# A change to a kernel

A Trainium2 kernel in raw Bass. Each change is traced through the code before it is run; then its result is given, and at the end why.

## The inputs

From the reference program:

~~~python
D_MODEL = 1024
BATCH = 1
SEQ = 512
DEPTH = 2
N_MIXERS = 4
D_FF = 2816
NORM_EPS = 1e-6
N_SUBLAYERS = 3
N_ADA = 3 * N_SUBLAYERS
POOL_WINDOWS = (2, 4, 8, 16)
POOL_GROUP = D_MODEL // len(POOL_WINDOWS)
POOL_MAX_W = max(POOL_WINDOWS)
FOX_HEADS = 16
FOX_HEAD_DIM = D_MODEL // FOX_HEADS
FOX_BLOCK = 128
S5_GROUP = 16
S5_GROUPS = D_MODEL // S5_GROUP
S5_STATE = 64
S5_DT_MIN = 1e-3
S5_DT_MAX = 1e-1
CONV_WIDTH = 3
LAYERS_PER_MIXER = tuple(len(range(m, DEPTH, N_MIXERS)) for m in range(N_MIXERS))
HEAD_DIM = 64
A_HEADS = 8
B_HEADS = 4
DILATED_CONFIGS = ((128, 1), (512, 4), (2048, 16))
MAX_WINDOW = 2048
Q_BLOCK = 128
A_WIDTH = A_HEADS * HEAD_DIM
B_QK_WIDTH = B_HEADS * 2 * HEAD_DIM
B_V_WIDTH = B_HEADS * 2 * HEAD_DIM
ATTN_IN = 3 * A_WIDTH + 2 * B_QK_WIDTH + B_V_WIDTH
ATTN_OUT = A_WIDTH + B_V_WIDTH
ATTN_SPLITS = (A_WIDTH, 2 * A_WIDTH, 3 * A_WIDTH, 3 * A_WIDTH + B_QK_WIDTH, 3 * A_WIDTH + 2 * B_QK_WIDTH)
LRU_WIDTH = D_MODEL
LRU_BLOCKS = 8
def setup_inputs(seed=0):
    out = dict(first_inputs(seed))
    for name, value in second_inputs(seed + 1).items():
        if name != "x":
            out[name + "_2"] = value
    return out
def setup_inputs(seed=0):
    import zlib
    import numpy as np
    out = dict(_drawn_inputs(seed))
    spreads = {}
    factors = {'norm_g': 3.893,
     'pool_scale': 3.228,
     'fox_q_gain': 8.0,
     'fox_k_gain': 8.0,
     'attn_norm_2': 3.626,
     'a_q_norm_2': 32.708,
     'a_k_norm_2': 40.372,
     'b_q_norm_2': 7.292,
     'b_k_norm_2': 7.352,
     'b_sub_norm_2': 157.857,
     'b_lam_q1_2': 32.448,
     'b_lam_k1_2': 200.0,
     'rec_norm_2': 20.439,
     'rec_conv_b_2': 13.783,
     'rec_gate_a_b_2': 58.646,
     'rec_gate_x_b_2': 57.278,
     'ffn_norm_2': 18.45,
     'ffn_conv_b_2': 31.924}
    for name, (base, spread) in spreads.items():
        noise = np.random.default_rng([zlib.crc32(name.encode()), seed]).standard_normal(out[name].shape)
        drawn = base * np.exp(spread * noise) if base else spread * noise
        out[name] = __import__('jax').numpy.asarray(drawn.astype(out[name].dtype))
    for name, factor in factors.items():
        out[name] = (out[name] * factor).astype(out[name].dtype)
    return out
~~~

## The kernel

This version passes the check below. Parts that the changes do not touch are left out, as marked.

~~~python
from contextlib import ExitStack
import numpy as np
import concourse.bass as bass
from concourse import mybir
F32, F32R, BF16, I32 = mybir.dt.float32, mybir.dt.float32r, mybir.dt.bfloat16, mybir.dt.int32
ALU = mybir.AluOpType
ACT = mybir.ActivationFunctionType
S, D, KT = 512, 1024, 8
DFF, FFN2 = 2816, 3072
NSUB = 6
ADA = 3 * D
EPS = 1e-6
RING = 4
HEADS, HD = 16, 64
MASKED = -1e30
RSQRT_SEED = float(0x5F3759DF)
SEG = [0, 128, 384, 768, 1280]
QORDER = (0, 2, 1, 3)
SUM_SLOT, LAST_SLOT = 3, 2
POOL_ORDER = (4, 5, 6, 7, 0, 1, 2, 3)
PIECE = 768
NPIECE = ADA // PIECE
LOG1P = [1 / 3, 1 / 5, 1 / 7, 1 / 9, 1 / 11, 1 / 13, 1 / 15]
_COLS = [("c", KT), ("adab", NSUB * 24), ("ng", NSUB * KT), ("pscale", KT), ("attn_norm", KT), ("rec_norm", KT),
# ... lines 25 to 27 left out
COL, NCOL = {}, 0
# ... lines 29 to 83 left out
    for st, after in zip(plan, plan[1:] + [None]):
        st["next"] = after if after is not None and after["kind"] == "norm" else None
    return plan, at["c"]
def chunks_to(nt, t):
    return ((t + 1) * nt + 7) // 8
def build(nc, A, out, upto=None):
    plan, NCH = make_plan(upto)
    ctx = ExitStack()
    with ctx:
        def sb(name, shape, dt=F32, at=None):
            return (at or ctx).enter_context(nc.sbuf_tensor(name, shape, dt))
        def sem(name):
            return ctx.enter_context(nc.semaphore(name))
# ... lines 97 to 99 left out
        X = sb("X", [128, KT, S])
        HH = sb("HH", [128, KT, S], F32R)
        HL = sb("HL", [128, KT, S], F32R)
        with ExitStack() as hidden:
            AH = sb("AH", [128, 12, S], F32R, hidden)
            AL = sb("AL", [128, 12, S], F32R, hidden)
# ... lines 106 to 108 left out
        with ExitStack() as temps:
            WK = sb("WK", [128, 4, S], F32, temps)
            SG = sb("SG", [128, 2, S], F32, temps)
            PR = sb("PR", [128, 2, S], F32, temps)
            HT = sb("HT", [128, 2, S], F32, temps)
            sb("spare", [128, 1280], F32, temps)
        SP_ = sb("SP_", [128, 2, 1280])
        PTS = sb("PTS", [128, 10, 128])
        TB = sb("TB", [128, 2, 1280])
# ... lines 118 to 130 left out
        NM = sb("NM", [128, 2, 4])
        Z = sb("Z", [128, 4, 4])
        rz = sb("rz", [128, 2, 4])
        QB = arena[:, 0:4096].rearrange("p (k t) -> p k t", k=KT)
        KB = arena[:, 4096:8192].rearrange("p (k t) -> p k t", k=KT)
        VB = arena[:, 8192:12288].rearrange("p (k c) -> p k c", k=4)
        XIN = QB.rearrange("p k t -> p (k t)").rearrange("p (a c) -> p a c", a=4)
        ADA0 = arena[:, 4096:12288].rearrange("p (a c) -> p a c", a=4)
        OT = acc[:, 0, 0:1024].rearrange("p (s q w) -> p s q w", s=2, q=4)
        OTMP = acc[:, 0, 1024:1536].rearrange("p (q w) -> p q w", q=4)
        LPAD = S + 16
        PADS = arena[:, 0:8 * LPAD].rearrange("p (k t) -> p k t", k=KT)
        SUMS = [arena[:, (8 + 2 * i) * LPAD:(10 + 2 * i) * LPAD].rearrange("p (k t) -> p k t", k=2) for i in range(5)]
        def window_sums(engine_add, pair, bufs):
            src, lo, sh, i = PADS[:, 2 * pair:2 * pair + 2, :], 0, 1, 0
            while sh < 2 << pair:
                dst = SUMS[bufs[i % len(bufs)]]
                lo += sh
                engine_add(dst[:, :, lo:LPAD], src[:, :, lo:LPAD], src[:, :, lo - sh:LPAD - sh])
                src, sh, i = dst, sh * 2, i + 1
            return src
        acc_tiles = acc[:, :, :].rearrange("p a c -> p (a c)").rearrange("p (k t) -> p k t", k=12)
        spare_tiles = piece[:, :, :].rearrange("p a c -> p (a c)").rearrange("p (k t) -> p k t", k=3)
        def lru_r(t):
            o = (4096 if t < 4 else 10240) + 512 * (t % 4)
            return arena[:, o:o + 512]
        def lru_i(t):
            return acc_tiles[:, t, :]
        def lru_t(t):
            return (SG if t % 4 < 2 else PR)[:, t % 2, :]
        def lru_a(t):
            return spare_tiles[:, t % 2, :]
        lru_x = spare_tiles[:, 2, :]
        def gelu_at(i):
            return acc_tiles[:, 8:12, :] if i == 0 else WK[:, :, :]
        PS = [ctx.enter_context(nc.psum_tensor(f"PS{i}", [128, 4, 512], F32)) for i in range(2)]
        def attend_bank(b, g):
            return PS[(g + b // 4) % 2][:, b % 4, :]
        negcum = nc.dram_tensor("negcum", (HEADS, S), F32, kind="Internal").ap()
        raw_full = [sem(f"raw_full{r}") for r in range(RING)]
        hi_done, lo_done, chunk_used, bank_free = sem("hi_done"), sem("lo_done"), sem("chunk_used"), sem("bank_free")
        par_in, x_in, const_done, mean_ready, seed_ready = (sem("par_in"), sem("x_in"), sem("const_done"), sem("mean_ready"),
                                                         sem("seed_ready"))
# ... lines 174 to 183 left out
        qk_square, qk_stat, qk_var, qk_root, qk_done, v_half = (sem("qk_square"), sem("qk_stat"), sem("qk_var"),
                                                        sem("qk_root"), sem("qk_done"), sem("v_half"))
        f_neg, f_exp, cum_done, cum_out = sem("f_neg"), sem("f_exp"), sem("cum_done"), sem("cum_out")
        bias_in = [sem("bias_in0"), sem("bias_in1")]
        score_done, s_ready, p_ready, tr_done, pt_act, pt_vec = (sem("score_done"), sem("s_ready"), sem("p_ready"),
                                                                 sem("tr_done"), sem("pt_act"), sem("pt_vec"))
        pv_done, pv_read, sub_normed, o_turned, o_hi, o_ready = (sem("pv_done"), sem("pv_read"), sem("sub_normed"), sem("o_turned"), sem("o_hi"),
                                                    sem("o_ready"))
        lam_dot, lam_exp, sp_neg, sp_exp = sem("lam_dot"), sem("lam_exp"), sem("sp_neg"), sem("sp_exp")
        pad_done, pool_out, tree_step, tree_done = sem("pad_done"), sem("pool_out"), sem("tree_step"), sem("tree_done")
        rc_base, rc_tap, rc_hi, rc_ready, gelu_done = (sem("rc_base"), sem("rc_tap"), sem("rc_hi"), sem("rc_ready"),
                                                       sem("gelu_done"))
        rc_conv, gates_done, tanh_done, exp_done, t_read = (sem("rc_conv"), sem("gates_done"), sem("tanh_done"),
                                                            sem("exp_done"), sem("t_read"))
        root_done, ix_done, y_prod, y_done, y_hi = (sem("root_done"), sem("ix_done"), sem("y_prod"),
                                                    sem("y_done"), sem("y_hi"))
        gelu_ready = sem("gelu_ready")
        out_rows, out_done = sem("out_rows"), sem("out_done")
        def P(name, i=0, n=1):
            c = COL[name] + i
            return par[:, c:c + n]
        def attn_scales(fox):
            return [0, 0, 1, 1] if fox else [2, 3, 4, 5]
        def qk_dst(fox, i):
            if fox:
                return (QB if i < 2 else KB)[:, 4 * (i % 2):4 * (i % 2) + 4, :]
            return (QB if i % 2 == 0 else KB)[:, 4 * (i // 2):4 * (i // 2) + 4, :]
        block = ctx.enter_context(nc.Block())
        @block.sync
        def _(sp):
            sp.dma_start(par[:, :], A["params"]).then_inc(par_in, 16)
            sp.dma_start(ident[:, :], A["ident"]).then_inc(par_in, 16)
            sp.dma_start(maskf[:, :], A["mask"]).then_inc(par_in, 16)
            sp.dma_start(bones[:, :], A["bones"]).then_inc(par_in, 16)
            sp.dma_start(XIN, A["x"].rearrange("b (a p) c -> p (b a) c", p=128)).then_inc(x_in, 16)
            def load(c, slot):
                sp.dma_start(raw[:, slot, :], A["stream"][c, :, :]).then_inc(raw_full[slot], 16)
            for k in range(KT):
                if k >= 4:
                    sp.wait_ge(ada0_step, k - 3)
                sp.dma_start(ADA0[:, k % 4, :], A["ada_w"][0, k * 128:(k + 1) * 128, 0:2 * D]).then_inc(ada0_in[k % 4], 16)
                if k in (4, 5) and k - 4 < NCH:
                    load(k - 4, k - 4)
            for c in range(2, min(RING, NCH)):
                load(c, c)
            rounds = NCH // RING
            if rounds > 1:
                with sp.Fori(1, rounds) as i:
                    for r in range(RING):
                        sp.wait_ge(lo_done, i * RING + (r + 1 - RING))
                        load(i * RING + r, r)
            for c in range(max(rounds, 1) * RING, NCH):
                sp.wait_ge(lo_done, c + 1 - RING)
                load(c, c % RING)
            for a in range(4):
                sp.wait_ge(out_rows, a + 1)
                sp.dma_start(out[0, a * 128:(a + 1) * 128, :], XIN[:, a, :]).then_inc(out_done, 16)
            sp.wait_ge(out_done, 64)
        @block.gpsimd
        def _(pl):
# ... lines 244 to 251 left out
            def load_piece(m):
                if m >= 2:
                    pl.wait_ge(pool_step, 2 * (m - 1))
                s, k, c, n = pieces[m]
                layer, sub = s // 3, s % 3
                pl.dma_start(piece[:, m % 2, 0:n], A["ada_w"][layer, k * 128:(k + 1) * 128, sub * ADA + c:sub * ADA + c + n])\
                    .then_inc(piece_in[m % 2], 16)
# ... lines 259 to 277 left out
                    def add(dst, a, b):
                        pl.tensor_tensor(dst, a, b, ALU.add).then_inc(tree_step, 1)
                        at["tree"] += 1
                        pl.wait_ge(tree_step, at["tree"])
# ... lines 282 to 285 left out
            for st in plan:
# ... lines 287 to 303 left out
                if st["kind"] == "rec":
                    for t in range(KT):
# ... lines 306 to 308 left out
                        pl.tensor_tensor(lru_x, AH[:, t, :].bitcast(F32), AL[:, t, :].bitcast(F32), ALU.add)\
                            .then_inc(ix_done, 1)
                        pl.wait_ge(gates_done, 2 * t + 2)
                        pl.wait_ge(ix_done, 2 * t + 1)
                        pl.tensor_tensor(lru_i(t), lru_i(t), lru_x, ALU.mult).then_inc(ix_done, 1)
        @block.scalar
        def _(act):
            at = dict(split=0)
            F = nc.scalar.activation
            def split(c, dc=0):
                r = c % RING
                act.wait_ge(raw_full[r], dc * 4 + 16 * (c // RING + 1))
                if c >= RING:
                    act.wait_ge(chunk_used, dc + (c + 1 - RING))
                F(wh[:, r, :], raw[:, r, :], ACT.Copy).then_inc(hi_done, 1)
            def split_until(n):
                while at["split"] < min(n, NCH):
                    split(at["split"])
                    at["split"] += 1
            def split_loop(n, dc):
                for c in range(at["split"], at["split"] + n):
                    split(c, dc)
# ... lines 331 to 338 left out
            def square(nm, k):
                n = nm["n"]
                if k % 4 < 3:
                    act.wait_ge(x_ready, nm["x"] - 6 + (k // 4) * 3 + k % 4 + 1)
                else:
                    act.wait_ge(bank_free, nm["g"] - 1 + k // 4)
                if 3 <= k <= 6:
                    act.wait_ge(sq_added, 6 * n + k - 2)
                slot = SUM_SLOT if k == 0 else LAST_SLOT if k == 7 else (k - 1) % 2
                F(WK[:, slot, :], X[:, k, :], ACT.Square).then_inc(sq_ready, 1)
            def tilewise_tail(st, c, nt):
                nm = st["next"]
                for t in range(4):
                    split_until(c + chunks_to(nt, t) + RING - 1)
                    if nm:
                        for k in (range(4) if t == 0 else ()):
                            square(nm, k)
                        square(nm, 4 + t)
                if not nm:
                    split_until(c + nt // 2 + RING)
            def head_exp(a, i):
                for m, qt in enumerate(QORDER):
                    act.wait_ge(s_ready, 4 * a + m + 1)
                    if m == 0 and i >= 4:
                        act.wait_ge(pv_read, a - 3)
                    seg = SP_[:, a % 2, SEG[qt]:SEG[qt + 1]]
                    F(seg, seg, ACT.Exp, bias=NM[:, a % 2, qt:qt + 1], scale=-1.0,
                      accum_out=Z[:, a % 4, qt:qt + 1]).then_inc(p_ready, 1)
            def hidden_group(st, e, g, c_end, cv, j, dt, it):
                act.wait_ge(chunk_used, c_end + it * 8)
                if st["conv"] is None:
                    F(SG[:, :, :], PS[g % 2][:, 0:2, :], ACT.Silu).then_inc(gate_act, 1)
# ... lines 371 to 387 left out
            for st in plan:
# ... lines 389 to 443 left out
                elif kind == "attproj":
# ... lines 445 to 450 left out
                    for i in range(4):
                        c_end = c + 4
                        split_until(c_end + RING)
                        act.wait_ge(chunk_used, c_end)
                        dst = qk_dst(st["fox"], i)
                        q = st["q"] + i
# ... lines 457 to 473 left out
                    split_until(c + 8 + RING - 1)
                    act.wait_ge(chunk_used, c + 8)
                    F(VB[:, 2:4, 512:1024], PS[(g + 1) % 2][:, 2:4, :], ACT.Copy).then_inc(v_half, 1)
                    split_until(c + 8 + RING)
# ... lines 478 to 493 left out
                elif kind == "rec":
                    c0, g0 = c, g
                    def rec_base(t):
                        col = COL["recconv"] + t * 5
                        F(WK[:, t % 4, :], PS[(g0 + t // 4) % 2][:, t % 4, :], ACT.Identity, bias=par[:, col + 4:col + 5],
                          scale=par[:, col + 3:col + 4]).then_inc(rc_base, 1)
                    def rec_hi(t):
                        act.wait_ge(rc_conv, t + 1)
                        F(AH[:, t, :], WK[:, t % 4, :], ACT.Copy).then_inc(rc_hi, 1)
                    split_until(c + 4 + RING)
                    act.wait_ge(chunk_used, c + 4)
                    for t in range(4):
                        rec_base(t)
                    for t in range(4):
                        rec_hi(t)
                    for t in range(4, KT):
                        split_until(c + 4 + (t - 3) + RING - 1)
                        act.wait_ge(chunk_used, c + 4 + (t - 3))
                        act.wait_ge(rc_ready, t - 3)
                        rec_base(t)
                        rec_hi(t)
                    g += 2
                    for h in range(2):
                        cg, tiles = c0 + 8 + 5 * h, range(4 * h, 4 * h + 4)
                        for i in range(2):
                            split_until(cg + RING + i)
                            act.wait_ge(chunk_used, cg + 1)
                            for t in tiles[2 * i:2 * i + 2]:
                                b = 2 * (t % 2)
                                F(lru_r(t), PS[g % 2][:, b, :], ACT.Sigmoid, bias=P("gbias", 2 * t)).then_inc(gates_done, 1)
                                F(lru_i(t), PS[g % 2][:, b + 1, :], ACT.Sigmoid, bias=P("gbias", 2 * t + 1))\
                                    .then_inc(gates_done, 1)
                            act.wait_ge(gates_done, 8 * h + 4 * (i + 1))
                            act.sem_inc(bank_free, 1)
                            g += 1
                        for t in tiles:
                            if h == 1:
                                act.wait_ge(y_done, t - 3)
                            F(lru_t(t), lru_r(t), ACT.Tanh, scale=sp4[:, 7, t:t + 1]).then_inc(tanh_done, 1)
                        split_until(cg + 1 + RING + 1)
                        for t in tiles:
                            act.wait_ge(tanh_done, t + 1)
                            F(lru_r(t), lru_r(t), ACT.Exp, scale=sp4[:, 5, t:t + 1]).then_inc(exp_done, 1)
                        for t in tiles:
                            split_until(cg + 1 + RING + 1 + t % 4 // 2)
                            act.wait_ge(t_read, t + 1)
                            F(lru_t(t), lru_t(t), ACT.Sqrt).then_inc(root_done, 1)
                        split_until(cg + 5 + RING - 1)
                        act.wait_ge(chunk_used, cg + 5)
                        if h == 1:
                            for t in range(4):
# ... lines 545 to 548 left out
                        act.wait_ge(gelu_ready, h + 1)
                        act.sem_inc(bank_free, 1)
                        split_until(cg + 5 + RING)
                        g += 1
                    for t in range(4, KT):
# ... lines 554 to 563 left out
        def _(dve):
            at = dict(split=0, step=0)
            TT, TS, STT = nc.vector.tensor_tensor, nc.vector.tensor_scalar, nc.vector.scalar_tensor_tensor
            def link(ins):
                at["step"] += 1
                ins.then_inc(vec_step, 1)
                dve.wait_ge(vec_step, at["step"])
            def split(c, dc=0):
                r = c % RING
                dve.wait_ge(hi_done, dc + (c + 1))
                TT(wl[:, r, :], raw[:, r, :], wh[:, r, :].bitcast(F32), ALU.subtract).then_inc(lo_done, 1)
            def split_until(n):
                while at["split"] < min(n, NCH):
                    split(at["split"])
                    at["split"] += 1
            def rsqrt(y, v, t, last=None):
                link(TS(y.bitcast(I32), v.bitcast(I32), -0.5, RSQRT_SEED, ALU.mult, ALU.add))
                for i in range(3):
                    link(TT(t, v, y, ALU.mult))
                    link(STT(t, t, -0.5, y, ALU.mult, ALU.mult))
                    ins = STT(y, t, 1.5, y, ALU.add, ALU.mult)
                    if i == 2 and last is not None:
                        ins.then_inc(last, 1)
                    else:
                        link(ins)
            def log1p_half(w, e, z, p):
                link(TS(z, e, 2.0, None, ALU.add))
                link(nc.vector.reciprocal(z, z))
                link(TT(w, e, z, ALU.mult))
                link(TT(z, w, w, ALU.mult))
                link(TS(p, z, LOG1P[-1], None, ALU.mult))
                for cc in LOG1P[-2::-1]:
                    link(STT(p, p, cc, z, ALU.add, ALU.mult))
                link(STT(w, p, 1.0, w, ALU.add, ALU.mult))
# ... lines 598 to 617 left out
            link(TS(lam[:, 5:6], lam[:, 4:5], -0.2, None, ALU.add))
            def add_out(st, g, c_end, first, gate):
                dve.wait_ge(chunk_used, c_end)
                for t in range(4):
                    k = first + t
                    x, p = X[:, k, :], PS[g % 2][:, t, :]
                    if gate is None:
                        ins = TT(x, p, x, ALU.add)
                    else:
                        ins = STT(x, p, gate[:, k:k + 1], x, ALU.mult, ALU.add)
                    ins.then_inc(x_ready if t < 3 else bank_free, 1)
            def ada0(k):
                dve.wait_ge(ada0_in[k % 4], 16 * (k // 4 + 1))
                if k == 0:
                    TS(acc[:, 0, 0:2 * D], ADA0[:, 0, :], cond[:, 0:1], None, ALU.mult).then_inc(ada0_step, 1)
                else:
                    dve.wait_ge(ada0_step, k)
                    STT(acc[:, 0, 0:2 * D], ADA0[:, k % 4, :], cond[:, k:k + 1], acc[:, 0, 0:2 * D],
                        ALU.mult, ALU.add).then_inc(ada0_step, 1)
            def add_square(nm, k):
                dve.wait_ge(sq_ready, 8 * nm["n"] + k + 1)
                if k > 1:
                    dve.wait_ge(sq_added, 6 * nm["n"] + k - 1)
                TT(WK[:, SUM_SLOT, :], WK[:, SUM_SLOT, :], WK[:, (k - 1) % 2, :], ALU.add).then_inc(sq_added, 1)
# ... lines 642 to 656 left out
            def tilewise_tail(st, c, g, nt, gate):
                nm = st["next"]
                for t in range(4):
                    split_until(c + chunks_to(nt, t) + RING - 1)
                    dve.wait_ge(chunk_used, c + chunks_to(nt, t))
                    k = 4 + t
                    x, p = X[:, k, :], PS[g % 2][:, t, :]
# ... lines 664 to 678 left out
            def head_scores(a, i, fox, g):
                dve.wait_ge(bias_in[a % 2], 16 * (a // 2 + 1))
                if i >= 2:
                    dve.wait_ge(tr_done, 3 * (a - 1))
                for bk, qts in ((0, (0, 2)), (1, (1,)), (2, (3,))):
                    dve.wait_ge(score_done, 3 * a + bk + 1)
                    for qt in qts:
                        w, o = 128 * (qt + 1), (128 if qt == 2 else 0)
                        bias = TB[:, a % 2, 0:w] if fox else TB[:, a % 2, SEG[qt]:SEG[qt + 1]]
                        nc.vector.tensor_tensor_reduce(
                            SP_[:, a % 2, SEG[qt]:SEG[qt + 1]], attend_bank(bk, g)[:, o:o + w], bias, -1.0, 3e38,
                            ALU.add, ALU.min, NM[:, a % 2, qt:qt + 1]).then_inc(s_ready, 1)
# ... lines 691 to 714 left out
            for st in plan:
# ... lines 716 to 743 left out
                    def finish_tile(k):
                        dve.wait_ge(hh_done, 8 * n + k + 1)
                        hh = HH[:, k, :].bitcast(F32)
                        if s is not None:
                            STT(HL[:, k, :], HT[:, k % 2, :], mod[:, s, k:k + 1], hh, ALU.add, ALU.subtract)\
                                .then_inc(h_ready, 1)
                        else:
                            TT(HL[:, k, :], HT[:, k % 2, :], hh, ALU.subtract).then_inc(h_ready, 1)
                    def pool_lo(pair):
                        dve.wait_ge(hh_done, 8 * n + 2 * pair + 2)
                        tiles = slice(2 * pair, 2 * pair + 2)
                        TT(HL[:, tiles, :], PADS[:, tiles, 16:LPAD], HH[:, tiles, :].bitcast(F32), ALU.subtract)\
                            .then_inc(h_ready, 2)
# ... lines 757 to 833 left out
                elif kind == "attproj":
                    if st["fox"]:
                        split_until(c + 1 + RING)
                        dve.wait_ge(chunk_used, c + 1)
                        z, e_, w, m = (WK[0:HEADS, i, :] for i in (0, 1, 2, 3))
                        p, zz, mn = SG[0:HEADS, 0, :], SG[0:HEADS, 1, :], PR[0:HEADS, 0, :]
# ... lines 840 to 869 left out
                    split_until(c + 4 + RING - 1)
                    dve.wait_ge(chunk_used, c + 4)
                    nc.vector.tensor_copy(VB[:, :, 0:512], PS[g % 2][:, :, :]).then_inc(bank_free, 1)
                    split_until(c + 4 + RING)
                    head_scores(st["a"], 0, st["fox"], g + 2)
                    split_until(c + 8 + RING - 1)
                    dve.wait_ge(chunk_used, c + 8)
                    nc.vector.tensor_copy(VB[:, 0:2, 512:1024], PS[(g + 1) % 2][:, 0:2, :]).then_inc(v_half, 1)
                    dve.wait_ge(v_half, 2 if st["fox"] else 4)
                    dve.sem_inc(bank_free, 1)
                    split_until(c + 8 + RING)
                elif kind == "attend":
                    a0, fox = st["a"], st["fox"]
                    for i in range(HEADS + 4):
# ... lines 884 to 898 left out
                        if 0 <= h < HEADS:
                            W = 128 if wide else 64
# ... lines 901 to 934 left out
                elif kind == "rec":
                    c0 = c
                    def y_lo(tiles):
                        for t in tiles:
                            dve.wait_ge(y_hi, t + 1)
                            TT(HL[:, t, :], gelu_at(t // 4)[:, t % 4, :], HH[:, t, :].bitcast(F32), ALU.subtract)\
                                .then_inc(o_ready, 1)
                    def rec_tap(t, tap):
                        sh, col = 3 - tap, COL["recconv"] + t * 5 + tap
                        if tap == 2:
                            dve.wait_ge(rc_base, t + 1)
                        else:
                            dve.wait_ge(rc_tap, (4 * (1 - tap) + t + 1) if t < 4 else 2 * t + 1 + (1 - tap))
                        y = WK[:, t % 4, sh:S]
                        STT(y, PS[(g0 + t // 4) % 2][:, t % 4, 0:S - sh], par[:, col:col + 1], y, ALU.mult, ALU.add)\
                            .then_inc(rc_tap if tap else rc_conv, 1)
                    def rec_lo(t):
                        dve.wait_ge(rc_hi, t + 1)
                        TT(AL[:, t, :], WK[:, t % 4, :], AH[:, t, :].bitcast(F32), ALU.subtract).then_inc(rc_ready, 1)
                    g0 = g
                    split_until(c + 4 + RING)
                    for tap in (2, 1, 0):
                        for t in range(4):
                            rec_tap(t, tap)
                    dve.wait_ge(rc_conv, 4)
                    dve.sem_inc(bank_free, 1)
                    for t in range(4):
                        rec_lo(t)
                    for t in range(4, KT):
                        split_until(c + 4 + (t - 3) + RING - 1)
                        for tap in (2, 1, 0):
                            rec_tap(t, tap)
                        if t == KT - 1:
                            dve.wait_ge(rc_conv, KT)
                            dve.sem_inc(bank_free, 1)
                        rec_lo(t)
                    for h in range(2):
                        cg = c0 + 8 + 5 * h
                        split_until(cg + 1 + RING)
                        for t in range(4 * h, 4 * h + 5):
                            if t < 4 * h + 4:
                                split_until(cg + 1 + RING + 1 + t % 4 // 2)
                                dve.wait_ge(exp_done, t + 1)
                                if t >= 2:
                                    dve.wait_ge(y_done, t - 1)
                                STT(lru_a(t), lru_r(t), 1.0, lru_t(t), ALU.add, ALU.mult).then_inc(t_read, 1)
                                dve.wait_ge(t_read, t + 1)
                                link(TS(lru_a(t), lru_a(t), -1.0, 1.0, ALU.mult, ALU.add))
                            if t > 4 * h:
                                u = t - 1
                                dve.wait_ge(root_done, u + 1)
                                link(STT(lru_r(u), lru_r(u), 1.0, lru_t(u), ALU.add, ALU.mult))
                                dve.wait_ge(ix_done, 2 * u + 2)
                                link(TT(lru_r(u), lru_r(u), lru_i(u), ALU.mult))
                                nc.vector.tensor_tensor_scan(lru_i(u), lru_a(u), lru_r(u), 0.0, ALU.mult, ALU.add)\
                                    .then_inc(y_done, 1)
                        split_until(cg + 5 + RING - 1)
                        if h == 1:
                            y_lo(range(4))
                            split_until(cg + 5 + RING)
                        for t in range(4):
                            dve.wait_ge(gelu_ready, h + 1)
                            dve.wait_ge(y_done, 4 * h + t + 1)
                            gel = gelu_at(h)[:, t, :]
                            TT(gel, lru_i(4 * h + t), gel, ALU.mult).then_inc(y_prod, 1)
                        if h == 0:
                            split_until(cg + 5 + RING)
                    y_lo(range(4, KT))
                elif kind == "finish":
                    for a in range(4):
                        dve.wait_ge(xt_done, KT + a + 1)
                        nc.vector.tensor_copy(XIN[:, a, :].rearrange("p (b c) -> p b c", b=2),
                                              PS[(g + a // 2) % 2][:, 2 * (a % 2):2 * (a % 2) + 2, :]).then_inc(out_rows, 1)
        @block.tensor
        def _(pe):
            MM = nc.tensor.matmul
            def unit(c, half, g, operands, first, last, dc=0, swap=False, lo_after=None):
                r = c % RING
                if half == 0:
                    pe.wait_ge(lo_done, dc + (c + 1))
                def weights(part, j):
                    return part[:, r, 512 * half + 128 * j:512 * half + 128 * j + 128]
                if lo_after:
                    for j in range(4):
                        MM(PS[g % 2][:, j, :], weights(wh, j), operands(j)[0], start=first, stop=False)
                        MM(PS[g % 2][:, j, :], weights(wl, j), operands(j)[0], start=False, stop=False)
                    pe.wait_ge(*lo_after)
                    for j in range(4):
                        mm = MM(PS[g % 2][:, j, :], weights(wh, j), operands(j)[1], start=False, stop=last)
                else:
                    for j in range(4):
                        xh, xl = operands(j)
                        if swap:
                            w = slice(512 * half, 512 * half + 512)
                            trio = ((xh, wh[:, r, w]), (xh, wl[:, r, w]), (xl, wh[:, r, w]))
                        else:
                            trio = ((weights(wh, j), xh), (weights(wh, j), xl), (weights(wl, j), xh))
                        for i, (l, x) in enumerate(trio):
                            mm = MM(PS[g % 2][:, j, :], l, x, start=(first and i == 0), stop=(last and i == 2))
                if half == 1:
                    mm.then_inc(chunk_used, 1)
            def group(c, g, n, tiles, ready=None, inserts=None, dc=0, dg=0, swap=False):
                if g >= 2:
                    pe.wait_ge(bank_free, dg + (g - 1))
                for k in range(n):
                    lo_after = None
                    for s_, v in (ready(k) if ready else ()):
                        if k == 0 and s_ is h_ready and not swap:
                            lo_after = (s_, v)
                            pe.wait_ge(hh_done, v)
                        else:
                            pe.wait_ge(s_, v)
                    unit(c + k // 2, k % 2, g, lambda j: tiles(k, j), k == 0, k == n - 1, dc, swap, lo_after)
                    if inserts and k in inserts:
                        inserts[k]()
            def ada_sums(nm, i0, i1, g=None):
                s = nm["s"]
                if s == 0 and i0 == 0:
                    pe.wait_ge(ada0_step, KT)
                else:
                    pe.wait_ge(ada_ready, s + 1)
                for i in range(i0, i1):
                    mm = MM(PS[(nm["g"] if g is None else g) % 2][:, 1, i:i + 1], acc[:, s % 2, 128 * i:128 * i + 128], ones[:, 0:1],
                            start=True, stop=True)
                if i1 in (16, 24):
                    mm.then_inc(ada_sum, 1)
            def keep_busy(g, n):
                for _ in range(n):
                    MM(PS[g % 2][:, 3, :], identb[:, :], maskb[:, :].unsqueeze(1).broadcast_to((128, 4, 128)),
                       start=True, stop=True, skip_group_check=True)
            def square_sums(nm, slot):
                if slot == SUM_SLOT:
                    pe.wait_ge(sq_added, 6 * nm["n"] + 6)
                else:
                    pe.wait_ge(sq_ready, 8 * nm["n"] + 8)
                for a in range(4):
                    mm = MM(PS[nm["g"] % 2][:, 0, a:a + 1], WK[:, slot, 128 * a:128 * a + 128], ones[:, 0:1],
                            start=(slot == SUM_SLOT and a == 0), stop=(slot == LAST_SLOT), skip_group_check=True)
                if slot == LAST_SLOT:
                    mm.then_inc(sq_used, 1)
            def tilewise(st, c, g, nt, operand, ready=None):
                nm = st["next"]
                pe.wait_ge(bank_free, g - 1)
                for b in range(4 * nt):
# ... lines 1079 to 1093 left out
                    if b % 8 == 7:
                        mm.then_inc(chunk_used, 1)
                if nm and nt == 2:
                    square_sums(nm, SUM_SLOT)
            def head_mms(h, fox, g):
                p0 = 64 * (h % 2)
                qs, ks = QB[p0:p0 + 64, h // 2, :], KB[p0:p0 + 64, h // 2, :]
                for bk, qts in ((0, (0, 2)), (1, (1,)), (2, (3,))):
                    for qt in qts:
# ... lines 1103 to 1106 left out
                        if fox:
                            mm = MM(dst[:, o + w - 128:o + w], identb[:, :], maskb[:, :],
                                    start=False, stop=True, skip_group_check=True)
                    mm.then_inc(score_done, 1)
            def h_tile(k, j):
                return HH[:, k, :], HL[:, k, :]
            def a_tile(k, j):
                return AH[:, k, :], AL[:, k, :]
            pe.wait_ge(par_in, 64)
            pe.wait_ge(const_done, 3)
            for st in plan:
                kind, c, g, n = st["kind"], st["c"], st["g"], st["n"]
                h_ready_at = lambda k: [(h_ready, 8 * n - 8 + k + 1)]
                if kind == "start":
                    pe.wait_ge(x_in, 16)
                    for k in range(KT):
                        for a in range(4):
                            mm = nc.tensor.transpose(PS[k // 4][:, k % 4, 128 * a:128 * a + 128],
                                                     XIN[:, a, 128 * k:128 * k + 128], ident[:, :])
                        mm.then_inc(xt_done, 1)
                elif kind == "norm":
                    ps, s = PS[g % 2], st["s"]
# ... lines 1129 to 1140 left out
                    for a in range(4):
                        mm = MM(ps[:, 2, 128 * a:128 * a + 128], st4[:, 1, a:a + 1].broadcast_to((128, 128)), ident[:, :],
                                start=True, stop=True)
                    mm.then_inc(rb_ready, 1)
                    if s == 0:
                        ada_sums(st, 0, 16)
# ... lines 1147 to 1177 left out
                elif kind == "attproj":
                    q, pend = st["q"], []
                    def stat(gq, t, idx):
                        def go():
                            pe.wait_ge(qk_square, idx + 1)
                            MM(PS[gq % 2][:, t, :], bones[:, :], WK[:, t, :], start=True, stop=True).then_inc(qk_stat, 1)
                        return go
                    if st["fox"]:
                        pe.wait_ge(bank_free, g - 1)
                        for k in range(KT):
# ... lines 1188 to 1192 left out
                            for i, (l, x) in enumerate(((wh[:, r, w], HH[:, k, :]), (wh[:, r, w], HL[:, k, :]),
                                                        (wl[:, r, w], HH[:, k, :]))):
                                mm = MM(PS[g % 2][:, 0, :], l, x, start=(k == 0 and i == 0), stop=(k == KT - 1 and i == 2))
                        mm.then_inc(chunk_used, 1)
                        c, g = c + 1, g + 1
                    inserts = None
# ... lines 1199 to 1205 left out
                                def first_scores(fox=st["fox"], g=g, q=st["q"]):
                                    pe.wait_ge(bank_free, g)
                                    pe.wait_ge(qk_done, 2 * q + 8)
                                    head_mms(0, fox, g + 1)
# ... lines 1210 to 1214 left out
                elif kind == "attend":
# ... lines 1216 to 1218 left out
                    for i in range(HEADS + 3):
# ... lines 1220 to 1223 left out
                        if 2 <= i <= HEADS + 1:
                            b, h = a - 2, i - 2
                            wide = not fox and h >= 8
                            W = 128 if wide else 64
# ... lines 1228 to 1232 left out
                            for m, (qt, kt) in enumerate(blocks):
                                mm = MM(attend_bank(7, g)[:, W * qt:W * qt + W], PTS[:, m, :], VB[:, kt, col:col + W],
                                        start=(kt == 0), stop=(kt == qt), skip_group_check=True)
                            mm.then_inc(pv_done, 1)
                        if 1 <= i <= HEADS:
                            b = a - 1
# ... lines 1239 to 1241 left out
                            for m, (qt, kt) in enumerate(blocks):
# ... lines 1243 to 1247 left out
                                if m in (3, 7, 9):
                                    mm.then_inc(tr_done, 1)
                        if i >= 4 and i % 2 == 0:
                            pair = (i - 4) // 2
# ... lines 1252 to 1257 left out
                            for qt in range(4):
                                mm = nc.tensor.transpose(attend_bank(3, g)[:, 128 * qt:128 * qt + 128],
                                                         OT[:, (a0 // 2 + pair) % 2, qt, :], ident[:, :])
                            mm.then_inc(o_turned, 1)
                elif kind == "project":
                    if st["src"] == "attend":
                        ga = g - 1
                        def ready(k):
                            if k == KT - 1:
                                return [(bank_free, ga + 1)]
                            return [(o_ready, st["o"] - (KT - 1) + k + 1)]
                    else:
                        def ready(k):
                            return [(o_ready, st["o"] - KT + k + 1)]
                    group(c, g, KT, h_tile, ready)
                    tilewise(st, c + 4, g + 1, KT, lambda j, k: (HH[:, k, :], HL[:, k, :]))
                elif kind == "rec":
                    group(c, g, KT, h_tile, h_ready_at)
                    tilewise(st, c + 4, g + 1, KT, lambda j, k: (HH[:, k, :], HL[:, k, :]))
                    c, g = c + 8, g + 2
                    for h in range(2):
                        for i in range(2):
                            pe.wait_ge(bank_free, g - 1)
                            pe.wait_ge(rc_ready, 4 * h + 2 * i + 2)
                            unit(c, i, g, lambda j, b=4 * h + 2 * i: (AH[:, b + j // 2, :], AL[:, b + j // 2, :]),
                                 True, True)
                            g += 1
                        group(c + 1, g, KT, h_tile)
                        c, g = c + 5, g + 1
                elif kind == "finish":
                    pe.wait_ge(bank_free, g)
                    for a in range(4):
                        for k in range(KT):
                            mm = nc.tensor.transpose(
                                PS[(g + a // 2) % 2][:, 2 * (a % 2) + k // 4, 128 * (k % 4):128 * (k % 4) + 128],
                                X[:, k, 128 * a:128 * a + 128], ident[:, :])
                        mm.then_inc(xt_done, 1)
def _pack(inp):
    f = {k: np.asarray(v) for k, v in inp.items()}
    units = []
    def rows(w, k):
        return w[128 * k:128 * k + 128]
    def dense(w, cols):
        for c in cols:
            for k in range(w.shape[0] // 128):
                units.append(rows(w, k)[:, c:c + 512])
    def tilewise(w, c):
        nk = w.shape[0] // 128
        blocks = [rows(w, k)[:, c + 128 * j:c + 128 * j + 128] for j in range(4) for k in range(nk)]
        for i in range(0, len(blocks), 4):
            units.append(np.concatenate(blocks[i:i + 4], 1))
    def project(w):
        dense(w, (0,))
        tilewise(w, 512)
# ... lines 1312 to 1347 left out
    for half in range(2):
# ... lines 1349 to 1358 left out
    def put(name, a):
        a = np.asarray(a)
        par[:a.shape[0], COL[name]:COL[name] + a.shape[1]] = a
    def cols(v):
        return np.asarray(v).reshape(-1, 128).T
# ... lines 1364 to 1370 left out
    for n_, k_ in (("fq", "fox_q_gain"), ("fk", "fox_k_gain"), ("aq", "a_q_norm_2"), ("ak", "a_k_norm_2"),
                   ("bq", "b_q_norm_2"), ("bk", "b_k_norm_2")):
        put(n_, cols(np.tile(f[k_][0], 2)))
# ... lines 1374 to 1405 left out
def kernel(**inputs):
# ... lines 1407 to 1413 left out
    A = {n: nc.dram_tensor("in_" + n, a.shape, mybir.dt.from_np(a.dtype), kind="ExternalInput").ap() for n, a in arrays.items()}
    out = nc.dram_tensor("out", (1, S, D), F32, kind="ExternalOutput").ap()
# ... lines 1416 to 1419 left out
~~~

## The check

Each version is built for the chip and then run in the instruction-level simulator with its race detector on. The run must end, and the outputs must be finite and agree with the reference within bounds. A version can fail by a data race, a semaphore race, a deadlock, NaN or inf, wrong values, a read of memory that it has not written, or a refusal by the build. The simulator fills memory that was never written with NaN and refuses most reads of bytes that still belong to an earlier tile.

## Change 1, to the kernel above

~~~diff
--- before.py
+++ after.py
@@ -193,7 +193,7 @@
         pad_done, pool_out, tree_step, tree_done = sem("pad_done"), sem("pool_out"), sem("tree_step"), sem("tree_done")
         rc_base, rc_tap, rc_hi, rc_ready, gelu_done = (sem("rc_base"), sem("rc_tap"), sem("rc_hi"), sem("rc_ready"),
                                                        sem("gelu_done"))
-        rc_conv, gates_done, tanh_done, exp_done, t_read = (sem("rc_conv"), sem("gates_done"), sem("tanh_done"),
+        rc_conv, gate_used, gates_done, tanh_done, exp_done, t_read = (sem("rc_conv"), sem("gate_used"), sem("gates_done"), sem("tanh_done"),
                                                             sem("exp_done"), sem("t_read"))
         root_done, ix_done, y_prod, y_done, y_hi = (sem("root_done"), sem("ix_done"), sem("y_prod"),
                                                     sem("y_done"), sem("y_hi"))
@@ -511,13 +511,18 @@
                         act.wait_ge(chunk_used, c + 4 + (t - 3))
                         act.wait_ge(rc_ready, t - 3)
                         rec_base(t)
-                        rec_hi(t)
+                        if t > 4:
+                            rec_hi(t - 1)
+                    rec_hi(KT - 1)
                     g += 2
                     for h in range(2):
                         cg, tiles = c0 + 8 + 5 * h, range(4 * h, 4 * h + 4)
                         for i in range(2):
-                            split_until(cg + RING + i)
-                            act.wait_ge(chunk_used, cg + 1)
+                            if i == 0:
+                                split_until(cg + RING)
+                                act.wait_ge(gate_used, h + 1)
+                            else:
+                                act.wait_ge(chunk_used, cg + 1)
                             for t in tiles[2 * i:2 * i + 2]:
                                 b = 2 * (t % 2)
                                 F(lru_r(t), PS[g % 2][:, b, :], ACT.Sigmoid, bias=P("gbias", 2 * t)).then_inc(gates_done, 1)
@@ -526,6 +531,7 @@
                             act.wait_ge(gates_done, 8 * h + 4 * (i + 1))
                             act.sem_inc(bank_free, 1)
                             g += 1
+                        split_until(cg + RING + 1)
                         for t in tiles:
                             if h == 1:
                                 act.wait_ge(y_done, t - 3)
@@ -964,10 +970,11 @@
                         split_until(c + 4 + (t - 3) + RING - 1)
                         for tap in (2, 1, 0):
                             rec_tap(t, tap)
-                        if t == KT - 1:
-                            dve.wait_ge(rc_conv, KT)
-                            dve.sem_inc(bank_free, 1)
-                        rec_lo(t)
+                        if t > 4:
+                            rec_lo(t - 1)
+                    dve.wait_ge(rc_conv, KT)
+                    dve.sem_inc(bank_free, 1)
+                    rec_lo(KT - 1)
                     for h in range(2):
                         cg = c0 + 8 + 5 * h
                         split_until(cg + 1 + RING)
@@ -988,9 +995,11 @@
                                 link(TT(lru_r(u), lru_r(u), lru_i(u), ALU.mult))
                                 nc.vector.tensor_tensor_scan(lru_i(u), lru_a(u), lru_r(u), 0.0, ALU.mult, ALU.add)\
                                     .then_inc(y_done, 1)
+                        if h == 1:
+                            y_lo(range(2))
                         split_until(cg + 5 + RING - 1)
                         if h == 1:
-                            y_lo(range(4))
+                            y_lo(range(2, 4))
                             split_until(cg + 5 + RING)
                         for t in range(4):
                             dve.wait_ge(gelu_ready, h + 1)
@@ -1008,7 +1017,7 @@
         @block.tensor
         def _(pe):
             MM = nc.tensor.matmul
-            def unit(c, half, g, operands, first, last, dc=0, swap=False, lo_after=None):
+            def unit(c, half, g, operands, first, last, dc=0, swap=False, lo_after=None, signal=None):
                 r = c % RING
                 if half == 0:
                     pe.wait_ge(lo_done, dc + (c + 1))
@@ -1033,6 +1042,8 @@
                             mm = MM(PS[g % 2][:, j, :], l, x, start=(first and i == 0), stop=(last and i == 2))
                 if half == 1:
                     mm.then_inc(chunk_used, 1)
+                elif signal:
+                    mm.then_inc(signal, 1)
             def group(c, g, n, tiles, ready=None, inserts=None, dc=0, dg=0, swap=False):
                 if g >= 2:
                     pe.wait_ge(bank_free, dg + (g - 1))
@@ -1280,7 +1291,7 @@
                             pe.wait_ge(bank_free, g - 1)
                             pe.wait_ge(rc_ready, 4 * h + 2 * i + 2)
                             unit(c, i, g, lambda j, b=4 * h + 2 * i: (AH[:, b + j // 2, :], AL[:, b + j // 2, :]),
-                                 True, True)
+                                 True, True, signal=gate_used if i == 0 else None)
                             g += 1
                         group(c + 1, g, KT, h_tile)
                         c, g = c + 5, g + 1
~~~

### Trace

1. The hunks, in order.
   - Semaphores: `gate_used` is added to a six-name tuple, with six `sem(...)` calls.
   - ACT, conv loop: `rec_hi(t)` becomes `rec_hi(t - 1)` for t > 4, with `rec_hi(KT - 1)` after the loop. It touches WK slots t % 4, AH and `rc_hi`.
   - ACT, gates: at i == 0 the wait is `gate_used >= h + 1`, at i == 1 `chunk_used >= cg + 1`. The second split moves behind both gate groups.
   - DVE, conv loop: `rec_lo` is delayed by one tile. The second `bank_free` increment moves behind the loop, after `rec_lo(6)`.
   - DVE, h == 1: `y_lo(range(2))` goes ahead of `split_until(cg + 5 + RING - 1)`, and `y_lo(range(2, 4))` stays.
   - PE: `unit` takes `signal`. The last matmul of half 0 increments it, and the gate unit i == 0 passes `gate_used`.

2. Is `gate_used` sound by itself? PE calls the unit with i == 0 once for each h, so the values are 1 and 2, and ACT waits for h + 1. `rec` indexes its other semaphores from zero, so the plan is taken to hold one such stage. `mm` is the last matmul of the unit. The Trainium skill says matmuls complete in program order, so the increment covers all four banks of that group. No other engine increments it.

3. WK slots after the delay. ACT at t = 4 waits `rc_ready >= 1`, given by `rec_lo(0)`, and rewrites slot 0. At t = 5 it waits for 2, runs `rec_base(5)`, then `rec_hi(4)`, which waits `rc_conv >= 5`. At t = 7 it waits for 4 and rewrites slot 3, which `rec_lo(3)` released. Tiles 4 to 7 occupy four distinct slots, so the longer life of each harms none.

4. Can the delayed pair deadlock? DVE at t = 5 runs its taps after `rc_base >= 6`, then `rec_lo(4)` waits `rc_hi >= 5`. ACT's `rec_hi(4)` needs `rc_conv >= 5`, which the taps of t = 4 gave. At t = 7 DVE needs `rc_base >= 8`. ACT reaches `rec_base(7)` after `chunk_used >= c + 8` and `rc_ready >= 4`, neither of which depends on the delayed `rec_lo`. `rec_lo(6)` needs `rc_hi >= 7`, which ACT gives after `rec_base(7)` with `rc_conv >= 7`. `rec_hi(7)` needs `rc_conv >= 8`, and the taps of t = 7 come before `rec_lo(6)` on DVE. No cycle.

   The tap counts are unchanged: eight `rc_tap` increments for t < 4, then t = 4 waits for 9 and 10.

5. `bank_free` in the gate stage. Let G be the g of the first projection group; the tilewise half is G + 1 and the h = 0 gates are G + 2 and G + 3. PE issues `pe.wait_ge(bank_free, g - 1)`: for i = 0 the value is G + 1, for i = 1 it is G + 2. The increments in this stretch are these:
   - D1: DVE, after `rc_conv >= 4`, raising the count to G + 1;
   - D2: DVE, after `rc_conv >= 8`, meant to raise it to G + 2;
   - A1: ACT, `act.sem_inc(bank_free, 1)` after gates_done >= 4, meant to raise it to G + 3.

   Before the change, A1 stood behind `act.wait_ge(chunk_used, cg + 1)`. Only the i = 1 unit gives that value, and that unit had waited for G + 2, hence D2 came before A1.

6. Is D2 still ahead of A1? A1 now stands behind `gate_used >= 1`. That comes from the unit i = 0, whose waits are `bank_free >= G + 1` (D1), `rc_ready >= 2` (`rec_lo(1)`) and `lo_done >= c0 + 9`. DVE reaches that last split at t = 5, through `split_until(c + 4 + 2 + RING - 1)` = c0 + 9. None of the three requires D2.

   The other waits of ACT before A1: `rec_hi(7)` waits `rc_conv >= 8`, which the last tap gives, and D2 comes later on DVE, after `rec_lo(6)`. `split_until(cg + RING)` reaches chunk c0 + 11; its raw load needs `lo_done >= c0 + 8`, met at DVE's t = 4, and its `chunk_used >= c0 + 8` is the tilewise end. `gates_done` is ACT's own. So no chain leads from D2 to A1.

   In the other direction, D2 needs `rc_hi >= 7` and `rc_conv >= 8`, neither of which follows A1. The two increments are concurrent. After `rec_hi(6)`, DVE still has at least `rec_lo(6)` and the wait to pass, while ACT has `rec_hi(7)`, the split of chunk c0 + 11, the wait for `gate_used`, four Sigmoids and a wait.

7. What does the PE wait for G + 2 then mean? With D1 in, either D2 or A1 lifts the count to G + 2. Two different increments from two engines can meet one wait, which is a semaphore race.

   Do the data suffer too? The i = 1 unit writes PS[(G + 3) % 2], the tensor the taps of tiles 4 to 7 read. Should A1 release it, A1 itself follows `rc_conv >= 8`, so all those reads are finished. The bytes are safe, and what is ambiguous is the count. The gelu group that follows waits for its own g - 1 = G + 3, which needs all three, so it is not ambiguous.

8. At h = 1, the earlier increments of `bank_free` are ACT's for the gates and gelu group of h = 0, in ACT's own order. The unit i = 0 waits for the release of the second gate group and i = 1 for the gelu release, both by ACT. The concurrency lies in h = 0 only.

9. Does reading i = 0 gates early collide with PE? ACT reads banks 0 to 3 of PS[(G + 2) % 2] while the unit i = 1 writes PS[(G + 3) % 2]. They are separate tensors, hence separate banks. `lru_r(0..1)` and `lru_i(0..1)` lie in parts of arena and acc which the unit does not read.

10. `y_lo(range(2))` ahead of the split: can it hang? It needs `y_hi >= 2`, and ACT's lines for it are left out in part. ACT first passes `split_until(cg + 8)` and `chunk_used >= cg + 5`. PE's group needs `lo_done >= cg + 5`. DVE at t = 7 has already split up to `cg + 1 + RING + 2` = cg + 7, so both are met, and the raw load of chunk cg + 7 needs only `lo_done >= cg + 4`. The printed lines show no cycle.

    The moved HL writes follow `y_hi`, which stands behind `chunk_used >= cg + 5`, after PE's last read of the old HL.

11. The late ACT split (chunk cg + 4) waits `chunk_used >= cg + 1`, already held from i = 1, and DVE's `split_until(cg + 1 + RING)` simply waits longer on `hi_done`. The i = 1 unit uses chunk cg itself, so it does not need that split.

12. Weighing: the delay, slots, `y_lo` move and `gate_used` hold. The replaced `chunk_used` wait was the only chain from DVE's second `bank_free` increment to ACT's first. Without it, PE's wait for the i = 1 gate group at h = 0 can be met by either. The ambiguity exists in the order graph on every schedule, while values would likely stay right. The forecast is that the race detector reports a semaphore race on `bank_free`; the remaining doubt is whether it flags a count whose data stay ordered.

Verdict before the run: it fails with a semaphore race (chance of passing: 22 in 100).

### Result

The version failed with a semaphore race.

~~~text
SemaphoreRace: Activation (I-4003) increments semaphore 107:bank_free from 110 to 111 and is not ordered after PE (I-18326)'s wait for it >= 110, which can be met by DVE (I-8013) (incremented it to 110) and also by this update: on hardware the wait may pass after either.
~~~

## Trying a fix

Step 6, with steps 5 and 7, found this fault: with G = 108, DVE's second increment (to 110) and ACT's first (110 to 111) are concurrent, so PE's `>= 110` for gate unit `i == 1` admits either. The repair tried here puts DVE's increment before ACT's. `rec_lo(KT - 1)` follows it on DVE, so ACT can wait for `rc_ready >= KT`, which leaves `gate_used` and the early Sigmoids alone.

~~~diff
--- before.py
+++ after.py
@@ -530,4 +530,6 @@
                                     .then_inc(gates_done, 1)
                             act.wait_ge(gates_done, 8 * h + 4 * (i + 1))
+                            if h == 0 and i == 0:
+                                act.wait_ge(rc_ready, KT)
                             act.sem_inc(bank_free, 1)
                             g += 1
~~~

ACT's first release now follows the eighth `rc_ready`, hence DVE's second `bank_free` increment, which the PE wait counts; that makes the later increment safe. No cycle is added: `rec_lo(7)` needs `rc_hi >= 8`, which ACT gave before the gates, and DVE's splits before it stop at `c0 + 9`, which ACT has also passed. Later releases come from ACT in order. The remaining risk is a second ordering, lost with the old `chunk_used` wait, in left-out lines. Chance of passing: 87 in 100.

The patched version passed the check.

The pass confirms that waiting for the eighth `rc_ready` puts DVE's second release before ACT's first, which cures the fault; the patched version was not run on a chip. ACT's first gate release now also waits for `rec_lo(7)`, one instruction more than the order needs, while the Sigmoids stay early. The printed `h == 1` releases are ACT's own and need no mending. No run tested the other hunks alone. The try has one detail wrong: DVE's splits before `rec_lo(7)` run to c0 + 11, by `split_until(c + 4 + (t - 3) + RING - 1)` at t = 7. ACT has split as far at its own t = 7 and goes to c0 + 12 before the gates, so no cycle arises.

## Why change 1 failed

The deciding rule, that one wait must not be open to two unordered updates, comes from the message. Before change 1, `act.wait_ge(chunk_used, cg + 1)` kept ACT's increment behind the end of the `i == 1` unit, and so behind the PE wait.

By the code the chip would not be harmed (not run): ACT's increment follows `rec_hi(7)`, so all reads of the bank set that the `i == 1` unit overwrites are finished. The gelu group's wait for G + 3 cannot pass without that same increment, which also follows ACT's reads of the set that this group overwrites.

The trace in hindsight. The forecast before the change was run was right, and steps 5 to 7 decided it.

Step 6 has one false detail: "met at DVE's t = 4". `split_until(c + 4 + RING)` already brings `lo_done` to c0 + 8 before that loop, and the t = 4 call, to c0 + 8 again, adds nothing. The conclusion stands.

The last sentence of step 7 is false. If ACT's first increment lets the `i == 1` unit through, that unit gives `chunk_used >= cg + 1`, and ACT's second increment can follow while DVE's second is still missing. The gelu group's wait for G + 3 does not need all three increments that step 5 lists, so it was ambiguous too. The patch orders this case as well, since ACT's second increment follows its first.

Step 10 rested in part on left-out lines for `y_hi`. Step 2 assumed a single `rec` stage.

The result settles step 12's doubt: the checker does flag a count whose data stay ordered. The patched version adds nothing but a wait and passes, so the delayed `rec_hi` and `rec_lo`, the moved `y_lo` and `gate_used` hold together in the simulator.

To carry over. When a wait is replaced by an earlier signal, list every increment that followed the old wait; if another engine also increments that counter, check that each moved increment is still ordered after the other engine's increments that a wait counts, or after that wait itself.
